# A change to a kernel

A Trainium2 kernel in raw Bass. Each change is traced through the code before it is run; then its result is given, and at the end why.

## The inputs

From the reference program:

~~~python
D_MODEL = 1024
BATCH = 1
SEQ = 1024
DEPTH = 1
DEC_BATCH = 8
DEC_SEQ = 1
PAST_LEN = 1024
PAGE_SIZE = 128
A_HEADS = 4
A_DK = 128
A_DV = 128
A_WIDTH = A_HEADS * A_DK
A_CHUNK = 64
B_WIDTH = 512
B_BLOCKS = 8
B_BW = B_WIDTH // B_BLOCKS
CONV_W = 4
LRU_C = 8.0
C_HEADS = 8
C_KV_HEADS = 2
C_GROUP = C_HEADS // C_KV_HEADS
C_DH = 64
C_WIDTH = C_HEADS * C_DH
CMP_LEN = 32
CMP_STRIDE = 16
SLC_BLK = 64
SLC_TOPN = 16
WINDOW = 512
Q_BLK = 128
SLC_QBLK = 32
ROPE_THETA = 10000.0
ATT_SCALE = C_DH ** -0.5
N_BRANCH = 3
BR_WIDTH = 512
C_KV_COLS = 6 * C_KV_HEADS * C_DH
IN_SIZES = (A_WIDTH, A_WIDTH, A_WIDTH, A_WIDTH, B_WIDTH, B_WIDTH, C_WIDTH, C_KV_COLS, 3 * C_HEADS, C_WIDTH, N_BRANCH * D_MODEL)
N_IN = sum(IN_SIZES)
ALPHA = (2 * DEPTH) ** 0.25
BETA = (8 * DEPTH) ** -0.25
LN_EPS = 1e-5
NEG_INF = -1e30
FORCED_SCORE = 1e9
kernel_name = 'hybrid_hgrn2_rglru_nsa_decoder_step'
~~~

The reference program's inputs, by name, type and shape:

~~~text
x_prompt: float32 [1, 1024, 1024]
x_sample: float32 [8, 1, 1024]
c_prompt: float32 [1, 1024]
c_sample: float32 [8, 1024]
cache_nsa_kv: float32 [1, 80, 128, 4, 2, 64]
page_table: int32 [8, 8]
state_win_kv: float32 [1, 8, 512, 2, 2, 64]
state_hgrn: float32 [1, 8, 4, 128, 128]
state_rglru: float32 [1, 8, 512]
state_conv: float32 [1, 8, 3, 512]
ada_w: float32 [1, 1024, 3072]
ada_b: float32 [1, 3072]
w_in: float32 [1, 1024, 7960]
a_lb: float32 [1, 512]
a_norm_g: float32 [1, 512]
b_conv_w: float32 [1, 4, 512]
b_conv_b: float32 [1, 512]
b_gate_a_w: float32 [1, 8, 64, 64]
b_gate_a_b: float32 [1, 512]
b_gate_x_w: float32 [1, 8, 64, 64]
b_gate_x_b: float32 [1, 512]
b_lambda: float32 [1, 512]
c_cmp_pos: float32 [1, 2, 32, 64]
c_cmp_w1: float32 [1, 2, 2048, 64]
c_cmp_w2: float32 [1, 2, 64, 64]
w_branch: float32 [1, 3, 512, 1024]
w_out: float32 [1, 1024, 1024]
ln_g: float32 [1, 1024]
ln_b: float32 [1, 1024]
~~~

## The kernel

This version passes the check below. Parts that the changes do not touch are left out, as marked.

~~~python
import concourse.bass as bass
from concourse import mybir
F32 = mybir.dt.float32
F32R = mybir.dt.float32r
BF16 = mybir.dt.bfloat16
I32 = mybir.dt.int32
ALU = mybir.AluOpType
ACT = mybir.ActivationFunctionType
AX = mybir.AxisListType.X
MUL, ADD, SUB, MAX, MIN = ALU.mult, ALU.add, ALU.subtract, ALU.max, ALU.min
P = 128
D = 1024
KT = D // P
NS = 8
T = 1024
NT = T // P
TC = NS + T
CH = TC // 3
# ... lines 19 to 36 left out
O_H = 0
# ... lines 38 to 40 left out
O_W = O_RAW + 3 * 1024
O_F = O_W + 8192
# ... lines 43 to 82 left out
class Ring:
    def __init__(self, nc, ctx, name, slots):
        self.full = ctx.enter_context(nc.semaphore(name + "_full"))
        self.free = ctx.enter_context(nc.semaphore(name + "_free"))
# ... lines 87 to 93 left out
    def acquire(self, eng):
        if self.p - self.p0 >= self.pslots:
            eng.wait_ge(self.free, self.p - self.pslots + 1)
        self.p += 1
        return (self.p - self.p0 - 1) % self.pslots
    def take(self, eng):
        self.c += 1
        eng.wait_ge(self.full, self.c)
        return (self.c - self.c0 - 1) % self.cslots
class Steps:
    def __init__(self, eng, own):
        self.eng, self.own, self.n = eng, own, {}
    def fire(self, ins, sem):
        ins.then_inc(sem, 1)
        self.n[sem.name] = self.n.get(sem.name, 0) + 1
        return self.n[sem.name]
    def mark(self, sem):
        self.eng.sem_inc(sem, 1)
        self.n[sem.name] = self.n.get(sem.name, 0) + 1
    def __call__(self, ins, sem=None):
        sem = sem or self.own
        self.eng.wait_ge(sem, self.fire(ins, sem))
# ... lines 116 to 135 left out
U_CZ, U_A, U_G, U_B, U_BG, U_M = 6, 8, 16, 18, 22, 23
U_BR = [U_M + i + (i > 9) for i in range(12)]
U_OUT = [U_M + 10, U_M + 13, U_M + 14, U_M + 15]
GATES = [(n, dt) for n in MERGE for dt in range(8)]
SGATES = range(6, 24)
GCH = 3 * len(SGATES)
# ... lines 142 to 148 stand in the diff
    return plan
GP = gate_chunks()
def attention_units():
    u = []
# ... lines 153 to 166 left out
def scores_due(u):
    def ahead(w):
        return min(w + 2, len(AU) - 1) if w + 2 < len(AU) and AU[w + 2][1] < 4 else min(w + 1, len(AU) - 1)
    first = ahead(u - 1) + 1 if u else 1
    return range(first, ahead(u) + 1)
def layer_program(nc, ctx, a, o):
    def sb(name, off, shape, dt=F32, parts=P):
        n = 1
        for x in shape:
            n *= x
        size = n * (2 if dt == BF16 else 4)
        assert 4 * off + size <= 4 * END, (name, off, size)
        t = nc.alloc_sbuf_tensor_at(name, [parts] + list(shape), dt, offset=BASE + 4 * off)
        return t[tuple([slice(None)] * (len(shape) + 1))]
    def sem(name):
        return ctx.enter_context(nc.semaphore(name))
    ps = ctx.enter_context(nc.psum_tensor("ps", [P, 8, 512], F32))
    H = [sb("h_hi", O_H, [KT, TC], F32R), sb("h_lo", O_H + KT * TC, [KT, TC], F32R)]
    Hf = [x.bitcast(F32) for x in H]
    G = sb("const_g", O_G, [GN])
    ID = G[:, 0:128]
    o_ = O_G + GN
    MOD = sb("mod", o_, [24, 9]); o_ += 216
# ... lines 190 to 203 left out
    halves_before = [0]
    for u in UNITS:
        halves_before.append(halves_before[-1] + u[2])
    halves_plain = halves_before[U_CZ]
    for u in range(U_CZ + 1, len(halves_before)):
        halves_before[u] += len(SGATES)
# ... lines 210 to 213 left out
          for i in range(3)]
    VB = sb("vs_spread", O_RAW + 2048, [NS, P])
    GST = sb("gate_stage", O_RAW + 2048, [2, CH])
    WX = [[sb("wx%d_%s" % (i, x), O_F + 8256 + 4128 * i + 2048 * j, [8, 256], F32R) for j, x in enumerate(("hi", "lo"))]
# ... lines 218 to 226 stand in the diff
        if u in U_OUT:
            return (WS[0], WX[0], WS[1], WX[1])[U_OUT.index(u)]
        return WS[u % 2]
# ... lines 230 to 236 stand in the diff
    PRMR = sb("prmr", o_ + 2048, [P], parts=60)
    CSTR = sb("cstr", o_ + 2176, [W], parts=32)
    MODR = sb("mod_rows", O_F + 16384, [2 * D], parts=9)
    GROW = sb("gate_rows", O_F + 8192, [D], parts=9)
    GBI = sb("gate_bias", O_F + 8192 + 1024, [D], parts=9)
    CT = sb("ct", O_F + 20224 + 1536, [8, 9])
    HRS = sb("hrs", o_ + 2760, [8, 8])
    POSR = sb("posr", o_ + 2832, [2, HD], parts=64)
    KV = sb("kv", O_F, [NT, 768])
    KTT = sb("kt", O_F + 6144, [4, T])
    QRT = sb("qrt", O_F + 10240, [4, T])
    CC = sb("const_c", O_F + 14336, [1792])
    QT = sb("qt", O_F + 16128, [4, T])
    o_ = O_F + 20224
# ... lines 251 to 257 left out
    CGT = sb("cgt", O_F + 5 * 768, [TC], parts=24)
# ... lines 259 to 266 left out
    o_ = O_F
# ... lines 268 to 271 left out
    KST = sb("kst", o_, [T]); o_ += 1024
# ... lines 273 to 275 left out
    assert o_ <= O_F + 16128
    o_ = O_F + 20224
# ... lines 278 to 322 left out
    SGA = sb("sga", o_, [TC]); o_ += TC
# ... lines 324 to 327 left out
    CA = sb("const_a", O_F + 1152 + 5280, [2176])
    STS = sb("sts", O_CS, [NS, P])
    OT = sb("ot", O_CS + 1024, [TC])
    ATT = sb("att", O_CS + 2056, [2, P])
    YH = [sb("y_hi", O_F, [4, TC], F32R), sb("y_lo", O_F + 4 * TC, [4, TC], F32R)]
    o_ = O_F + 8 * TC
    BXP = sb("bxp", o_, [2, 8 + 3 + T]); o_ += 2 * 1040
    BZ = sb("bz", o_, [2, TC]); o_ += 2 * TC
    BU = sb("bu", o_, [2, TC]); o_ += 2 * TC
    BR = sb("br", o_, [TC]); o_ += TC
    BI = sb("bi", o_, [TC]); o_ += TC
    BA = sb("ba", o_, [TC]); o_ += TC
    BT = sb("bt", o_, [TC]); o_ += TC
    BHS = sb("bhs", o_, [TC]); o_ += TC
# ... lines 342 to 345 left out
    YC = [sb("yc_hi", O_H, [4, TC], F32R), sb("yc_lo", O_H + 4 * TC, [4, TC], F32R)]
    ACC = sb("acc", O_F + 8 * TC, [8, TC])
    o_ = O_F + 16 * TC
    TMM = sb("tmm", o_, [CH]); o_ += CH
    YST = sb("yst", o_, [TC * 2]); o_ += 2 * TC
    SGM = [sb("sgm%d" % i, O_CS + TC * i if i < 2 else o_ + TC * (i - 2), [TC]) for i in range(4)]
    o_ += 2 * TC
# ... lines 353 to 355 left out
    XRL = sb("xrl", O_F, [3, D])
    RR = sb("rr", O_F + 3072, [2, D])
    YY = sb("yy", O_F + 5120, [2, D])
    LNG = sb("lng", O_F + 7168, [D])
    LNB = sb("lnb", O_F + 16 * TC, [D])
    BST = sb("bst", O_F + 16 * TC + 1024, [2, 6])
    BAG = sb("bag", O_F + 16 * TC + 1040, [4])
    scratch = [nc.dram_tensor("y_spill%d" % n, [P, 4, TC], F32, kind="Internal").ap() for n in range(2)]
    vs_rows = nc.dram_tensor("vs_rows", [4, NS * P], F32, kind="Internal").ap()
    gate_dram = nc.dram_tensor("gate_spill", [len(GATES), P, TC], F32, kind="Internal").ap()
# ... lines 366 to 372 stand in the diff
    gw_in = [sem("gw_in%d" % i) for i in range(2)]
    pg_in = [sem("pg_in%d" % i) for i in range(2)]
    pgc_in = [sem("pgc_in%d" % i) for i in range(2)]
    sg_in, sg_before = pg_in + pgc_in, [12 * 16 * NS // 2] * 2 + [16 * 16 * NS // 2] * 2
    outs = sem("outs")
    gate_full, gate_free = sem("gate_full"), sem("gate_free")
    gate_out = [sem("gate_out%d" % i) for i in range(2)]
    spilled = sem("spilled")
    half_split = sem("half_split")
    w_used = sem("w_used")
    own = {n: sem("own_" + n) for n in ("act", "dve", "pool")}
    kv_out = []
    def ring(name, slots):
        return Ring(nc, ctx, name, slots)
    ev = {}
    def e(name):
        if name not in ev:
# ... lines 390 to 397 stand in the diff
    ta = ring("ta", 1)
    tv = ring("tv", 1)
    sa = ring("sa", 1)
    sv, base = tr, {}
    pz = ring("pz", 4)
    tz = tq
    pq = ring("pq", 2)
    pf = ring("pf", 2)
    y_sent = [sem("y_sent%d" % i) for i in range(2)]
# ... lines 407 to 413 left out
    def yc_transposes(pe, t):
        pe.wait_ge(e("yc_tok"), t)
        b = tz.acquire(pe)
        for i in range(4):
            last = nc.tensor.transpose(ps[:, 4 + b, P * i:P * i + P], YTK[:, (t - 1) % 2, P * i:P * i + P], ID)
        last.then_inc(tz.full, 1)
    def yc_out(act, st, t):
        q = tz.take(act)
# ... lines 422 to 431 left out
    out_order = [(0, 0), (1, 0), (0, 1), (1, 1)] + [(t, half) for t in range(2, 9) for half in range(2)]
    block = ctx.enter_context(nc.Block())
    @block.sync
    def _(sp):
# ... lines 436 to 439 left out
        for k, src in ((0, a["c_sample"]), (8, a["c_prompt"])):
            sp.dma_start(C9[k:k + src.shape[0], :], src).then_inc(ld["g"], 16)
        sp.dma_start(G, const_g).then_inc(ld["g"], 16)
        r = 0
        for n in ("ada_b", "a_norm_g", "b_conv_w", "b_conv_b", "b_gate_a_b", "b_gate_x_b", "b_lambda"):
            src = a[n]
            src = (src[0] if len(src.shape) == 2 else src[0].rearrange("w c -> (w c)")).rearrange("(j p) -> j p", p=P)
            sp.dma_start(PRMR[r:r + src.shape[0], :], src).then_inc(ld["g"], 16)
            r += src.shape[0]
        sp.dma_start(CSTR[0:24, :], a["state_conv"][0].rearrange("b w c -> (b w) c")).then_inc(ld["g"], 16)
        sp.dma_start(CSTR[24:32, :], a["state_rglru"][0]).then_inc(ld["g"], 16)
        for h in range(2):
            sp.dma_start(POSR[:, h, :], a["c_cmp_pos"][0].rearrange("c j d -> (c j) d")).then_inc(ld["g"], 16)
# ... lines 453 to 466 stand in the diff
            n = half[0]
            half[0] += 1
            if n >= 3:
                sp.wait_ge(half_split, n - 2 if n < raw_two else n - 1)
            c = 0
            for col, w in runs:
                if name.startswith("br"):
                    src = a["w_branch"][0, int(name[2])].rearrange("(k p) n -> p k n", p=P)[:, :, col:col + w]
                elif name == "out":
                    src = a["w_out"][0].rearrange("(k p) n -> p k n", p=P)[:, 4 * hf:4 * hf + 4, col:col + w]
                else:
                    src = win.rearrange("(k p) n -> p k n", p=P)[:, 4 * hf:4 * hf + 4, col:col + w]
                sp.dma_start(RAW[:, raw_slot(n), :, c:c + w], src).then_inc(raw_in[raw_slot(n)], 16)
                c += w
# ... lines 481 to 492 stand in the diff
            load_unit(u)
        sp.wait_ge(e("gate_row"), 1)
        sp.dma_start(gate_rows, GROW).then_inc(adw_in[0], 16)
        for u in range(4, 6):
            load_unit(u)
        def load_w1(c, sem_):
            for h in range(2):
                hp = slice(64 * h, 64 * h + 64)
# ... lines 501 to 511 left out
        load_w1(1, ld["w1"])
        sp.wait_ge(e("w1_zero"), 3)
        for h in range(2):
            hp = slice(64 * h, 64 * h + 64)
            for c in range(2):
                sp.dma_start(W2B[hp, c, hp], a["c_cmp_w2"][0, c]).then_inc(ld["w1"], 16)
        sp.dma_start(KP[0:1, :], a["page_table"].rearrange("b (o n) -> o (b n)", o=1)).then_inc(ld["cc"], 16)
# ... lines 519 to 524 left out
        def load_gate_weights(f):
            n, dt = GATES[SGATES[f]]
# ... lines 527 to 534 left out
        def load_more_gate_weights(upto):
            while gl[0] < min(upto, len(SGATES)):
                load_gate_weights(gl[0])
                gl[0] += 1
        sp.wait_ge(e("s4_start"), 1)
        sp.wait_ge(ld["cc"], 32)
# ... lines 541 to 543 left out
        for b in range(NS):
# ... lines 545 to 549 left out
            for j in range(8):
                rows = page(j)
                hp = slice(64 * (j % 2), 64 * (j % 2) + 64)
                for par in range(2):
                    dst = PGC[hp, b % 2, j // 2, :].rearrange("q (x par d) -> q par x d", x=4, par=2)[:, par]
                    src = rows.rearrange("o (q par) c -> q par (o c)", par=2)[:, par, 0:256].rearrange("q (x d) -> q x d", x=4)
                    sp.dma_start(dst, src).then_inc(pgc_in[b % 2], 16)
            if b == 0:
                for c in range(2):
# ... lines 559 to 565 stand in the diff
                sp.dma_start(PG[:, b % 2, j, :], page(j).rearrange("o p c -> p (o c)")[:, 256:512]).then_inc(pg_in[b % 2], 16)
            wv = swin[b].rearrange("(t p) c -> p t c", p=P)
            sp.dma_start(WR[1:P, b % 2, 0, :], wv[1:P, 0, :]).then_inc(pg_in[b % 2], 16)
            sp.dma_start(WR[:, b % 2, 1:4, :], wv[:, 1:4, :]).then_inc(pg_in[b % 2], 16)
            sp.dma_start(WR[0:1, b % 2, 0, :], CS[b:b + 1, 1024:1280]).then_inc(pg_in[b % 2], 16)
            sp.dma_start(NVR[:, b % 2, :], CS[b:b + 1, 896:1024]).then_inc(pg_in[b % 2], 16)
# ... lines 572 to 579 stand in the diff
            out_dma(win_s[b, 0:511, :], swin[b, 1:512, :])
        load_unit(U_A)
        load_half(U_A + 1, 0)
        sp.wait_ge(e("yc_done"), 1)
        sp.dma_start(scratch[0], YF).then_inc(spilled, 16)
        sp.dma_start(CA, const_a).then_inc(ld["cc"], 16)
        load_half(U_A + 1, 1)
        def head_out(h):
# ... lines 588 to 594 left out
            if h < 3:
                sp.dma_start(STS, a["state_hgrn"][0, :, h + 1].rearrange("b k v -> k b v")).then_inc(ld["sts"], 16)
        sp.dma_start(STS, a["state_hgrn"][0, :, 0].rearrange("b k v -> k b v")).then_inc(ld["sts"], 16)
        for h in range(1, 4):
            load_unit(U_A + 2 * h)
            load_half(U_A + 2 * h + 1, 0)
            if h >= 2:
                head_out(h - 2)
            load_half(U_A + 2 * h + 1, 1)
        load_unit(U_G)
        head_out(2)
        load_unit(U_G + 1)
        load_unit(U_B)
        load_half(U_B + 1, 0)
        sp.wait_ge(gate_out[1], 16 * (GCH // 2) + 64)
        head_out(3)
        load_half(U_B + 1, 1)
        for j in range(4):
            if j >= 2:
                load_unit(U_B + j)
# ... lines 615 to 617 left out
            for x, n in enumerate(("b_gate_a_w", "b_gate_x_w")):
                for q in range(2):
                    hp = slice(64 * q, 64 * q + 64)
# ... lines 621 to 636 left out
        def y_in(m, hf):
# ... lines 638 to 640 left out
            sp.dma_start(YST, scratch[m - 1][:, 2 * hf:2 * hf + 2].rearrange("p c t -> p (c t)")).then_inc(ld["x"], 16)
# ... lines 642 to 657 left out
        sp.wait_ge(adw_in[0], 80)
        sp.dma_start(GB, gate_rows[8:9].to_broadcast([P, D])).then_inc(ld["g"], 16)
        sp.dma_start(GSR, gate_rows).then_inc(ld["g"], 16)
        sp.wait_ge(e("y_used"), 3)
        for t in (LNG, a["ln_g"]), (LNB, a["ln_b"]):
            sp.dma_start(t[0], t[1][0:1].to_broadcast([P, D])).then_inc(ld["g"], 16)
        load_half(U_OUT[3], 0)
        load_half(U_OUT[3], 1)
        for t in range(9):
            if t >= 3:
                sp.wait_ge(e("x_used"), t - 2)
            if t:
                sp.dma_start(XRL[:, t % 3], xv[:, t - 1]).then_inc(adw_in[t % 3], 16)
            else:
                sp.dma_start(XRL[0:8, 0], a["x_sample"].rearrange("b t d -> (b t) d")).then_inc(adw_in[0], 16)
# ... lines 673 to 680 left out
    def _(pool):
        st = Steps(pool, own["pool"])
# ... lines 683 to 735 left out
        pool.wait_ge(gate_full, GCH - 3)
        split_unit(U_CZ)
        pool.wait_ge(gate_full, GCH)
# ... lines 739 to 765 left out
        def sample_states(h):
# ... lines 767 to 769 left out
            pool.wait_ge(ld["sts"], 16 * (h + 1))
            st(nc.gpsimd.tensor_tensor(STS, STS, decay.unsqueeze(2).to_broadcast([P, NS, P]), MUL))
            pool.wait_ge(vb_in, vs_before + 16 * (h + 1))
# ... lines 773 to 802 left out
    def _(pe):
        mm = nc.tensor.matmul
        def split_product(out, wt, ht, ks, wcols, hcols, w_is_lhs):
            last = None
            n = len(ks)
            for i, k in enumerate(ks):
                for j, (x, y) in enumerate(((0, 0), (0, 1), (1, 0))):
                    wa, ha = wt[x][:, k, wcols], ht[y][:, k, hcols]
                    l, r = (wa, ha) if w_is_lhs else (ha, wa)
                    last = mm(out, lhsT=l, rhs=r, start=(i == 0 and j == 0), stop=(i == n - 1 and j == 2))
            return last
        def weights(u):
            pe.wait_ge(half_split, halves_before[u + 1])
        def drain(*rings):
            for r in rings:
                if r.p:
                    pe.wait_ge(r.free, r.p)
        pe.wait_ge(ld["g"], (2 + 1 + 7 + 2 + 2) * 16)
        nc.tensor.transpose(ps[:, 7, 0:60], PRMR, ID[0:60, 0:60])
        for j in range(4):
            nc.tensor.transpose(ps[:, 7, 64 + 32 * j:96 + 32 * j], CSTR[:, P * j:P * j + P], ID[0:32, 0:32])
        for k in range(8):
            last = nc.tensor.transpose(ps[:, 7, 192 + 9 * k:201 + 9 * k], C9[:, P * k:P * k + P], ID[0:9, 0:9])
        last = nc.tensor.transpose(ps[:, 7, 448:512], POSR.rearrange("p h d -> p (h d)"), ID[0:64, 0:64])
        last.then_inc(e("cols_psum"), 1)
        pe.wait_ge(e("ct_ready"), 1)
        def modulation(i):
            pe.wait_ge(adw_in[i % 4], 16 * (i // 4 + 1))
            if i >= 2:
                pe.wait_ge(e("mod_row"), i - 1)
            for k in range(8):
                last = mm(ps[0:9, 4 + i % 2, 0:256], lhsT=CT[:, k, :], rhs=ADW[:, i % 4, k, :], start=(k == 0), stop=(k == 7))
            last.then_inc(e("ada_used"), 1)
        def modulation_columns(i):
            pe.wait_ge(e("mod_row"), i + 1)
            for j in (2 * i, 2 * i + 1):
                last = nc.tensor.transpose(ps[:, 6, 9 * j:9 * j + 9], MODR[:, P * j:P * j + P], ID[0:9, 0:9])
            last.then_inc(e("cols_psum"), 1)
        for i in range(8):
            modulation(i)
# ... lines 843 to 861 stand in the diff
        def transpose_q(t):
            pe.wait_ge(e("q_tok"), t)
            b = tq.acquire(pe)
            for i in range(4):
                last = nc.tensor.transpose(ps[:, 4 + b, P * i:P * i + P], QTOK[:, P * i:P * i + P], ID)
            last.then_inc(tq.full, 1)
            pe.wait_ge(e("q_roped"), t)
            b = tr.acquire(pe)
            for i in range(4):
                last = nc.tensor.transpose(ps[:, 6 + b, P * i:P * i + P], QRTOK[:, P * i:P * i + P], ID)
# ... lines 872 to 887 stand in the diff
                b = tq.acquire(pe)
                for i in range(2):
                    last = nc.tensor.transpose(ps[:, 4 + b, P * i:P * i + P], KV[:, t - 1, P * i:P * i + P], ID)
                last.then_inc(tq.full, 1)
            else:
                c = 256 if u == 4 else 512
                pe.wait_ge(e("k_roped"), 8 * (u - 4) + t)
                b = tr.acquire(pe)
                nc.tensor.transpose(ps[:, 6 + b, 0:P], KV[:, t - 1, c:c + P], ID).then_inc(tr.full, 1)
        for j in range(2):
            b = p1.acquire(pe)
            for x in range(2):
                pe.wait_ge(adw_in[2 * j + x], 48)
                for k in range(8):
                    last = mm(ps[0:9, b, 256 * x:256 * x + 256], lhsT=CT[:, k, :], rhs=ADG[:, 2 * j + x, k, :], start=(k == 0), stop=(k == 7))
            last.then_inc(p1.full, 1)
        weights(2)
        for c in range(3):
            b = p1.acquire(pe)
            last = split_product(ps[:, b, 0:CH], wslot(2), H, range(8), slice(0, P), slice(CH * c, CH * c + CH), True)
# ... lines 908 to 913 stand in the diff
            c0, n = (0, NS) if t == 0 else (NS + P * (t - 1), P)
            last = nc.tensor.transpose(ps[0:n, b, 24 * t:24 * t + 24], CGT[:, c0:c0 + n], ID[0:24, 0:24])
        last.then_inc(p1.full, 1)
        for u in range(3, 6):
            weights(u)
            for t in range(9):
                b = p1.acquire(pe)
                last = split_product(ps[:, b, 0:256], wslot(u), H, range(8), slice(0, 256), tok_cols(t), False)
                last.then_inc(p1.full, 1)
                if t >= 2:
                    transpose_k(u, t - 1)
            pe.wait_ge(p1.full, p1.p)
            pe.sem_inc(w_used, 1)
            transpose_k(u, 8)
        drain(p1, tq, tr)
        for c in range(2):
            if c:
                pe.wait_ge(ld["w1"], (2 + 4) * 16)
# ... lines 932 to 968 left out
        def transposes(u):
            k, t, hh, g, k0, n = AU[u]
            pe.wait_ge(e("p_exp"), u + 1)
            for c in range(0, n, 4):
# ... lines 973 to 977 left out
                last.then_inc(rg.full, 1)
# ... lines 979 to 1011 left out
        def gates(b, i):
            for n in GP.get((b, i), ()):
# ... lines 1014 to 1016 left out
                if n:
                    pe.wait_ge(gate_free, n)
                split_product(ps[:, 1, 0:CH], WG[f % 3], H, range(8), slice(0, P), slice(CH * c, CH * c + CH), True).then_inc(gate_full, 1)
# ... lines 1020 to 1025 left out
        nc.tensor.transpose(ps[:, 2, 128:136], CS[:, 768:896], ID[0:8, 0:8]).then_inc(e("q_cols"), 1)
        pe.wait_ge(e("q_bd"), 1)
        def page_transposes(b, groups):
# ... lines 1029 to 1034 left out
            for i in groups:
# ... lines 1036 to 1040 left out
                last.then_inc(rg.full, 1)
# ... lines 1042 to 1056 left out
        pe.wait_ge(ld["w1"], (2 + 4 + 6) * 16)
# ... lines 1058 to 1060 left out
        for b in range(NS):
# ... lines 1062 to 1074 left out
            for g in range(2):
                gc = slice(64 * g, 64 * g + NCMP)
# ... lines 1077 to 1098 left out
            nc.tensor.transpose(ps[0:NCMP, 7, 404:412], PCS[:, 1:1 + NCMP], ID[0:8, 0:8])
            for i in range(8):
                nc.tensor.transpose(ps[:, 7, 412 + 8 * i:420 + 8 * i], SRW[:, P * i:P * i + P], ID[0:8, 0:8])
            nc.tensor.transpose(ps[0:1, 7, 476:484], SRW[:, 1024:1025], ID[0:8, 0:8])
            for i in range(3):
                nc.tensor.transpose(ps[:, 7, 484 + 8 * i:492 + 8 * i], PW8[:, P * i:P * i + P], ID[0:8, 0:8])
            nc.tensor.transpose(ps[:, 6, 0:8], PW8[:, 384:512], ID[0:8, 0:8]).then_inc(e("s_pt"), 1)
# ... lines 1106 to 1111 left out
            for i in range(4):
                last = mm(ps[:, 6, 24:32], lhsT=WR[:, s, i, P:2 * P], rhs=PTS[:, 80 + 8 * i:88 + 8 * i], start=(i == 0), stop=(i == 3))
            last.then_inc(e("s_pv"), 1)
            gates(b, 9)
# ... lines 1116 to 1127 stand in the diff
        pe.wait_ge(pz.full, 9)
        pe.sem_inc(w_used, 2)
        yc_transposes(pe, 8)
        pe.wait_ge(e("cs_cz"), 1)
        mm(ps[0:64, 6, 0:512], lhsT=G[0:8, GE8:GE8 + 64], rhs=CS[:, 1304:1816], start=True, stop=True)
        mm(ps[0:64, 7, 0:24], lhsT=G[0:8, GE8:GE8 + 64], rhs=CS[:, 1280:1304], start=True, stop=True)
        for i in range(3):
            last = nc.tensor.transpose(ps[0:64, 7, 32 + P * i:32 + P * i + P], OTS[:, i, :], ID)
# ... lines 1136 to 1141 left out
        drain(pz, tz)
        def feature_group(rg, bank0, wt, wcols):
            for c in range(3):
                b = rg.acquire(pe)
                last = split_product(ps[:, bank0 + b, 0:CH], wt, H, range(8), wcols, slice(CH * c, CH * c + CH), True)
                last.then_inc(rg.full, 1)
        def a_group(h, i):
            u = U_A + 2 * h + i // 6
            if i % 6 == 0:
                weights(u)
            if i < 3 or (i >= 6 and h % 2):
                b, rg = pq.acquire(pe), pq
                last = split_product(ps[:, b, 0:CH], wslot(u), H, range(8), slice(P, 2 * P) if i >= 9 else slice(0, P),
                                     slice(CH * (i % 3), CH * (i % 3) + CH), True)
            elif i < 6:
                b, rg = pf.acquire(pe), pf
                last = split_product(ps[:, 3 + b, 0:CH], wslot(u), H, range(8), slice(P, 2 * P),
                                     slice(CH * (i % 3), CH * (i % 3) + CH), True)
            else:
                b, rg = pf.acquire(pe), pf
                for x, t in enumerate([0] if i == 6 else [2 * i - 13, 2 * i - 12]):
                    last = split_product(ps[:, 3 + b, 256 * x:256 * x + 256], wslot(u), H, range(8), slice(0, 256), tok_cols(t), False)
            last.then_inc(rg.full, 1)
            if i == 5 or i == 11 - (h + 1) % 2:
                pe.wait_ge(rg.full, rg.p)
                pe.sem_inc(w_used, 1)
        def a_gate(i):
            u = U_G + i // 6
            if i % 6 == 0:
                weights(u)
            b = pf.acquire(pe)
            x, c = i % 6 // 3, i % 3
            split_product(ps[:, 3 + b, 0:CH], wslot(u), H, range(8), slice(P * x, P * x + P),
                          slice(CH * c, CH * c + CH), True).then_inc(pf.full, 1)
            if i % 6 == 5:
                pe.wait_ge(pf.full, pf.p)
                pe.sem_inc(w_used, 1)
        natt = [0]
        def a_levels(h, c):
# ... lines 1181 to 1186 left out
            cc = slice(P * (c % 2), P * (c % 2) + P)
# ... lines 1188 to 1191 left out
            mm(ps[:, 6, 384:512], lhsT=XQ[:, q % 2, 9, cc], rhs=S["q"][:, tc], start=True, stop=True).then_inc(e("att_full"), 1)
# ... lines 1193 to 1195 left out
            nc.tensor.transpose(ps[:, 2, 0:P], XQ[:, q % 2, 8, cc], ID).then_inc(e("kot_full"), 1)
        def a_output(h, c):
# ... lines 1198 to 1200 left out
            cc = slice(P * (c % 2), P * (c % 2) + P)
# ... lines 1202 to 1218 left out
        def a_norm(h):
            for c in range(3):
# ... lines 1221 to 1223 left out
                mm(ps[:, 3 + b, 0:CH], lhsT=ONES, rhs=SGA[:, CH * c:CH * c + CH], start=True, stop=True).then_inc(pf.full, 1)
# ... lines 1225 to 1245 left out
        drain(pq, pf)
# ... lines 1247 to 1250 left out
        def columns_out(j):
            pe.wait_ge(e("oc_cols"), j + 1)
            nc.tensor.transpose(ps[0:20, 6, P * j:P * j + P], OCO[:, j % 2, 0:20], ID).then_inc(e("oc_rows"), 1)
        for j in range(5):
# ... lines 1255 to 1257 left out
            if j:
                pe.wait_ge(gw_in[(j - 1) % 2], 64 * ((j + 1) // 2))
                pe.wait_ge(e("u_ready"), j)
                for x in range(2):
                    for c in range(3):
# ... lines 1263 to 1265 left out
                        last.then_inc(ta.full, 1)
            if j < 4:
                feature_group(act3, 0, wslot(U_B + j), slice(P, 2 * P))
            else:
                weights(U_BG)
                for x in range(2):
                    feature_group(act3, 0, wslot(U_BG), slice(P * x, P * x + P))
                    base["sg%d" % x] = act3.p
            pe.wait_ge(act3.full, act3.p)
# ... lines 1275 to 1277 left out
        drain(act3, ta)
        tv.restart_filling(8)
        for m in range(3):
            for dp in range(4):
                u = U_BR[4 * m + dp]
                yt = YC if m == 1 else YH
                weights(u)
# ... lines 1285 to 1288 left out
                for x in range(2):
                    for c in range(3):
                        b = tv.acquire(pe)
                        last = split_product(ps[:, b, 0:CH], wslot(u), yt, range(4), slice(P * x, P * x + P),
                                             slice(CH * c, CH * c + CH), True)
                        last.then_inc(tv.full, 1)
                pe.wait_ge(tv.full, tv.p)
# ... lines 1296 to 1298 left out
        drain(tv)
        tv.restart_filling(4)
        pe.wait_ge(e("acc_low"), 8)
        for t, half in out_order:
            b = tv.acquire(pe)
            for q in (2 * half, 2 * half + 1):
                if t == 0:
                    weights(U_OUT[q])
                last = split_product(ps[:, b, 256 * (q % 2):256 * (q % 2) + 256], wslot(U_OUT[q]), H, range(8), slice(0, 256), tok_cols(t), False)
            last.then_inc(tv.full, 1)
    @block.scalar
    def _(act):
        st = Steps(act, own["act"])
        A = nc.scalar.activation
        CP = ACT.Copy
        act.wait_ge(e("ct_ready"), 1)
        st(A(LN[:, 16:20], PRM[:, 56:60], ACT.Abs))
# ... lines 1316 to 1334 stand in the diff
                src = ps[:, b, :].rearrange("p (g h d) -> p g h d", g=2, h=4)
                dst = QTOK.rearrange("p (h g d) -> p g h d", g=2, h=4)
                st(A(dst, src, CP), e("q_tok"))
                st.mark(p1.free)
# ... lines 1339 to 1356 stand in the diff
        for u in range(3, 6):
            c = (u - 3) * 256
            for t in range(9):
                b = p1.take(act)
                if t == 0:
                    st(A(CS[:, 512 + c:768 + c], ps[0:8, b, 0:256], CP), p1.free)
                else:
                    st(A(KV[:, t - 1, c:c + 256], ps[:, b, 0:256], CP), e("kv_tok"))
                    st.mark(p1.free)
# ... lines 1366 to 1370 left out
        for c in range(2):
            act.wait_ge(e("hid"), c + 1)
            for h in range(2):
                hp = slice(64 * h, 64 * h + 64)
                ins = A(HKV[hp, c, 64 * h:64 * h + NCMP], ps[hp, 1 + c, 0:NCMP], ACT.Gelu_apprx_tanh, bias=PB[hp, c:c + 1])
                st(ins, e("hid_gelu") if h else None)
        def exps(u):
# ... lines 1378 to 1381 left out
            if k == 0:
                st(A(PR[:, u % 3, 0:512], SC, ACT.Exp, scale=SCALE), e("p_exp"))
            else:
                s = score_banks(u)[0]
                src = ps[:, s:s + 2, :].rearrange("p b c -> p (b c)")[:, 0:P * n]
                st(A(PR[:, u % 3, 0:P * n], src, ACT.Exp, bias=NM[:, u % 4:u % 4 + 1], scale=SCALE,
                     accum_out=SM[:, t % 2, 8 * k + 2 * hh + g:8 * k + 2 * hh + g + 1]), e("p_exp"))
        def ta_out(u):
            n = min(4, AU[u][5])
            ta.take(act)
            if u >= 2:
                act.wait_ge(e("pv_done"), u - 1)
            st(A(PT[:, u % 2, 0:P * n], ps[:, 4, 0:P * n], CP), ta.free)
# ... lines 1395 to 1408 left out
        def gates(b, i):
            for n in GP.get((b, i), ()):
                f, c, s = n // 3, n % 3, n % 2
                act.wait_ge(gate_full, n + 1)
                if n >= 2:
                    act.wait_ge(gate_out[s], 16 * (n // 2))
                st(A(GST[:, s], ps[:, 1, 0:CH], ACT.Tanh, scale=0.5), gate_free)
                act.dma_start(gate_dram[SGATES[f]][:, CH * c:CH * c + CH], GST[:, s]).then_inc(gate_out[s], 16)
# ... lines 1417 to 1461 left out
        for t in range(9):
            act.wait_ge(pz.full, t + 1)
# ... lines 1464 to 1476 left out
        def a_group(h, i):
            S = AS[h % 2]
            c = i % 3
            cc = slice(CH * c, CH * c + CH)
            if i < 3 or (i >= 6 and h % 2):
                n = a_product(h, i)
                act.wait_ge(pq.full, n + 1)
# ... lines 1484 to 1499 left out
            else:
                b = pf.take(act)
                if i == 6:
                    for hh in range(2):
                        vs = AV[(h + hh) % 3]["vs"]
                        st(A(vs, ps[0:8, 3 + b, P * hh:P * hh + P], CP), pf.free if hh else None)
                        act.dma_start(vs_rows[h + hh].rearrange("(b v) -> b v", b=NS), vs).then_inc(vs_out, 16)
# ... lines 1507 to 1510 left out
        def a_gate(i):
# ... lines 1512 to 1517 left out
            if c == 2:
                act.dma_start(gate_dram[2 + i // 3], dst).then_inc(gate_out[1], 16)
# ... lines 1520 to 1551 left out
        def a_sample(h):
            if h:
                act.wait_ge(e("sts_done"), h)
            else:
                act.wait_ge(half_split, raw_two)
                for i in range(2):
                    act.wait_ge(gate_out[i], 16 * (GCH // 2))
            act.wait_ge(vs_out, vs_before + 32 * (h // 2 + 1))
            act.dma_start(VB.rearrange("p b v -> p (b v)"), vs_rows[h:h + 1].to_broadcast([P, NS * P])).then_inc(vb_in, 16)
# ... lines 1561 to 1580 left out
        for j in range(5):
# ... lines 1582 to 1612 left out
            if j < 4:
                for c in range(3):
                    b = act3.take(act)
                    st(A(BZ[:, j % 2, CH * c:CH * c + CH], ps[:, b, 0:CH], CP), act3.free)
            if j:
                act.wait_ge(e("b_om"), jj + 1)
                st(A(BT, BT, ACT.Sqrt, scale=2.0))
# ... lines 1620 to 1623 left out
        for d in range(8):
            act.wait_ge(e("sg_used"), 16 + d + 1)
            st(A(H[0][:, d], ACC[:, d], CP, scale=0.5), e("acc_high"))
        for t in range(9):
            act.wait_ge(e("var_ready"), t + 1)
            st(A(LN[:, 8 + t % 2:9 + t % 2], BAG[:, 1:2], ACT.Sqrt, bias=G[:, GEPS:GEPS + 1]), e("sd_ready"))
    @block.vector
    def _(v):
        st = Steps(v, own["dve"])
        V = nc.vector
        tt, ts, stt, cp = V.tensor_tensor, V.tensor_scalar, V.scalar_tensor_tensor, V.tensor_copy
# ... lines 1635 to 1647 left out
        for i in range(8):
            v.wait_ge(e("ada_used"), i + 1)
            st(cp(MODR[:, 256 * i:256 * i + 256], ps[0:9, 4 + i % 2, 0:256]), e("mod_row"))
        v.wait_ge(e("cols_psum"), 9)
        st(tt(MOD[:, 0:16, :], ps[:, 6, 0:144].rearrange("p (j c) -> p j c", c=9), bc(PRM[:, 0:16].unsqueeze(2), [P, 16, 9]), ADD))
        st(V.tensor_scalar_add(MOD[:, 8:16, :], MOD[:, 8:16, :], 1.0), e("mod_ready"))
        v.wait_ge(e("cols_psum"), 10)
        st(tt(HRS, ps[:, 7, 320:384].rearrange("p (d b) -> p d b", d=8), MOD[:, 8:16, 0:8], MUL))
# ... lines 1656 to 1666 stand in the diff
            ta_ = RTA[0:parts, 0:64 * n].rearrange("p (h d) -> p h d", d=HD)
            tb_ = RTB[0:parts, 0:64 * n].rearrange("p (h d) -> p h d", d=HD)
            tab = tab.unsqueeze(1)
            st(tt(ta_, x, bc(tab[:, :, 0:64], [parts, n, 64]), MUL))
# ... lines 1671 to 1673 left out
        def qr_out(t):
            q = tr.take(v)
            st(cp(QRT[:, :, P * (t - 1):P * t], ps[:, 6 + q, :].rearrange("p (h c) -> p h c", h=4)), tr.free)
        v.wait_ge(ld["cc"], 16)
        for t in range(1, 9):
            v.wait_ge(e("q_tok"), t)
            if t >= 2:
                v.wait_ge(tr.full, t - 1)
# ... lines 1682 to 1688 left out
        v.wait_ge(adw_in[0], 64)
        st(tt(GROW, GROW, GBI, ADD), e("gate_row"))
        v.wait_ge(adw_in[0], 80)
        for u in (4, 5):
            c = 256 * (u - 3)
            def kr_out(t):
                q = tr.take(v)
# ... lines 1696 to 1707 left out
        st.mark(e("kv_done"))
        for c in range(2):
            if c:
                v.wait_ge(ld["w1"], (2 + 4) * 16)
# ... lines 1712 to 1868 left out
        for t in range(1, 9):
            v.wait_ge(e("z_sig"), t)
            if t >= 3:
                v.wait_ge(tz.full, base["tz"] + t - 2)
# ... lines 1873 to 1897 left out
        v.wait_ge(ld["cc"], 48)
# ... lines 1899 to 1902 left out
        def a_group(h, i):
            S = AS[h % 2]
            c = i % 3
            cc = slice(CH * c, CH * c + CH)
# ... lines 1907 to 1920 left out
        def a_factors(h, q):
# ... lines 1922 to 1924 left out
            for i in range(8):
# ... lines 1926 to 1932 left out
                xv = x.rearrange("p (n two m) -> p n two m", two=2, m=m)[:, :, 1, :]
# ... lines 1934 to 1989 left out
        def b_conv(j):
# ... lines 1991 to 1996 left out
            for i in (1, 2, 3):
                st(stt(up, in0=xp[:, i:i + T], scalar=cw[i], in1=up, op0=MUL, op1=ADD))
# ... lines 1999 to 2005 left out
        def b_recurrence(j):
# ... lines 2007 to 2014 left out
            st(V.tensor_tensor_scan(BHS[:, NS:TC], BA[:, NS:TC], BI[:, NS:TC], 0.0, MUL, ADD))
# ... lines 2016 to 2018 left out
            st(tt(YH[1][:, j], BA, YH[0][:, j].bitcast(F32), SUB))
            oc = OCO[:, s]
            st(cp(oc[:, 0:8], BXP[:, s, 0:8]))
            st(cp(oc[:, 8:11], BXP[:, s, 8 + T:11 + T]))
            st(cp(oc[:, 11:12], BHS[:, TC - 1:TC]))
# ... lines 2024 to 2026 left out
            st.mark(e("oc_cols"))
            st.mark(e("b_done"))
# ... lines 2029 to 2034 left out
        st.mark(e("oc_done"))
        st.mark(e("y_split"))
        tv.restart_emptying(8)
        n = 0
        def y_split(m, hf):
            if m == 1:
                v.wait_ge(w_used, U_M)
# ... lines 2042 to 2048 stand in the diff
                st(tt(dst[1][:, 2 * hf + i], src, dst[0][:, 2 * hf + i].bitcast(F32), SUB))
            st.mark(e("yst_used"))
            if hf:
                st.mark(e("y_split"))
        def acc_low(d):
            v.wait_ge(e("acc_high"), d + 1)
            st(stt(H[1][:, d], in0=ACC[:, d], scalar=0.5, in1=Hf[0][:, d], op0=MUL, op1=SUB), e("acc_low"))
        for m in range(3):
            for dt in range(8):
                if m < 2 and dt in (2, 5):
                    y_split(m + 1, dt // 5)
                if n < 2:
                    v.wait_ge(act3.free, base["sg%d" % n])
                else:
                    v.wait_ge(sg_in[n % 4], sg_before[n % 4] + 16 * (n // 4 + n % 4 // 2))
                for c in range(3):
                    b = tv.take(v)
                    cc = slice(CH * c, CH * c + CH)
                    dst = ACC[:, dt, cc] if m == 0 else TMM
                    st(stt(dst, in0=SGM[n % 4][:, cc], scalar=1.0, in1=ps[:, b, 0:CH], op0=ADD, op1=MUL), tv.free)
                    if m:
                        st(tt(ACC[:, dt, cc], ACC[:, dt, cc], TMM, ADD))
                st.mark(e("sg_used"))
# ... lines 2072 to 2075 left out
        v.wait_ge(ld["g"], 14 * 16 + 64)
        tv.restart_emptying(4)
        v.wait_ge(e("y_used"), 3)
        def gated(t, half):
            r = P if t else NS
            gate = GB if t else GSR[0:8]
            b = tv.take(v)
            hc = slice(512 * half, 512 * half + 512)
            st(tt(RR[0:r, t % 2][:, hc], gate[:, hc], ps[0:r, b, :], MUL), tv.free)
        for t, half in out_order[:3]:
            gated(t, half)
        for t in range(9):
# ... lines 2088 to 2094 left out
            v.wait_ge(adw_in[t % 3], (80 if t % 3 == 0 else 48) + 16 * (t // 3 + 1))
# ... lines 2096 to 2136 left out
~~~

## The check

Each version is built for the chip and then run in the instruction-level simulator with its race detector on. The run must end, and the outputs must be finite and agree with the reference within bounds. A version can fail by a data race, a semaphore race, a deadlock, NaN or inf, wrong values, a read of memory that it has not written, or a refusal by the build. The simulator fills memory that was never written with NaN and refuses most reads of bytes that still belong to an earlier tile. The race detector takes semaphore waits and drains, with what follows from them, as order. Queue order serves between TensorE's matmuls and transposes, except in the row-tile case below; on another engine it does not order a compute instruction's write after an earlier compute instruction's read, whatever the distance. It also counts as data races, when nothing orders them, two engines on one PSUM bank and 32-partition quadrant, reads included; two matmuls from different row tiles of one tiling mode into one bank and quadrant; and two Pool instructions in which different Q7 cores both read or both write the same 16 partitions, the cores being counted from each operand's start partition. A wait on an engine's compute instruction covers its earlier compute instructions. Most reads of SBUF or PSUM bytes last written under another tensor's name are refused, padding included.

## Change 1, to the kernel above

~~~diff
--- before.py
+++ after.py
@@ -142,7 +142,7 @@
 def gate_chunks():
     plan, n = {}, 0
     for key, count in ([(("start", 0), 2), (("start", 1), 2)]
-                       + [((b, i), 1) for b in range(NS) for i in ((2, 3, 4, 6, 7, 8) if b < NS - 1 else range(1, 9))]):
+                       + [((b, i), 1) for b in range(NS) for i in ((2, 3, 4, 6, 7) if b == NS - 1 else (1, 2, 3, 4, 6, 7, 8) if b % 2 else (2, 3, 4, 6, 7, 8))]):
         plan[key] = range(n, n + count)
         n += count
     assert n == GCH
@@ -218,9 +218,9 @@
           for i in range(2)]
     WB = [[sb("wb%d_%s" % (i, x), O_W + 4096 + 2048 * i + 1024 * j, [4, 256], F32R) for j, x in enumerate(("hi", "lo"))]
           for i in range(2)]
-    raw_two = halves_before[U_A]
+    raw_two = halves_before[U_CZ] + len(SGATES)
     def raw_slot(n):
-        return n % 3 if n < raw_two else (n - raw_two + 1) % 2
+        return n % 3 if n < raw_two else (n - raw_two) % 2
     def wslot(u):
         if u in U_BR:
             return WB[U_BR.index(u) % 2]
@@ -230,7 +230,7 @@
     XIN = sb("xin", O_F, [NT, D])
     ADW = sb("adw", O_F + 8192, [4, 8, 256])
     ADG = sb("adg", O_F, [4, 8, 256])
-    HRAW = sb("hraw", O_F + 16384, [2, T])
+    HRAW = sb("hraw", O_F + 16384, [4, 512])
     o_ = O_F + 18432
     XS = sb("xs", o_, [D], parts=NS)
     C9 = sb("c9", o_ + 1024, [D], parts=9)
@@ -366,7 +366,7 @@
     gate_rows = nc.dram_tensor("gate_rows_dram", [9, D], F32, kind="Internal").ap()
     win = a["w_in"][0]
     const_g, const_c, const_a = a["const_g"], a["const_c"], a["const_a"]
-    ld = {n: sem("ld_" + n) for n in ("g", "x", "cc", "w1", "sts")}
+    ld = {n: sem("ld_" + n) for n in ("g", "x", "x2", "cc", "w1", "sts")}
     adw_in = [sem("adw_in%d" % i) for i in range(4)]
     w1_first, w1_before = adw_in[3], 48
     raw_in = [sem("raw_in%d" % i) for i in range(3)]
@@ -390,8 +390,8 @@
             ev[name] = sem(name)
         return ev[name]
     act3 = ring("xt", 4)
-    hraw_ring = ring("hraw", 2)
-    vs_out, vb_in, vs_before = hraw_ring.full, hraw_ring.free, 8
+    hraw_ring = ring("hraw", 4)
+    vs_out, vb_in, vs_before = hraw_ring.full, hraw_ring.free, 16
     p1 = ring("p1", 4)
     tq = ring("tq", 2)
     tr = ring("tr", 2)
@@ -453,14 +453,6 @@
         sp.dma_start(XS, a["x_sample"].rearrange("b t d -> (b t) d")).then_inc(ld["x"], 16)
         adv = a["ada_w"][0].rearrange("(k p) n -> p k n", p=P)
         xv = a["x_prompt"][0].rearrange("(t p) d -> p t d", p=P)
-        for i in range(8):
-            if i >= 4:
-                sp.wait_ge(e("ada_used"), i - 3)
-            sp.dma_start(ADW[:, i % 4], adv[:, :, 256 * i:256 * i + 256]).then_inc(adw_in[i % 4], 16)
-            if i < 4:
-                sp.dma_start(XIN[:, i], xv[:, i]).then_inc(ld["x"], 16)
-        for i in range(4, 8):
-            sp.dma_start(XIN[:, i], xv[:, i]).then_inc(ld["x"], 16)
         half = [0]
         def load_half(u, hf):
             name, runs, nh = UNITS[u]
@@ -481,12 +473,21 @@
         def load_unit(u):
             for hf in range(UNITS[u][2]):
                 load_half(u, hf)
-        load_unit(0)
-        load_unit(1)
+        for i in range(8):
+            if i >= 4:
+                sp.wait_ge(e("ada_used"), i - 3)
+            sp.dma_start(ADW[:, i % 4], adv[:, :, 256 * i:256 * i + 256]).then_inc(adw_in[i % 4], 16)
+            if i < 4:
+                sp.dma_start(XIN[:, i], xv[:, i]).then_inc(ld["x"], 16)
+            elif i < 7:
+                load_half((i - 4) // 2, (i - 4) % 2)
+        for i in range(4, 8):
+            sp.dma_start(XIN[:, i], xv[:, i]).then_inc(ld["x2"], 16)
+        load_half(1, 1)
         sp.wait_ge(act3.full, 16)
         for i in range(4):
             sp.dma_start(ADG[:, i], adv[:, :, 2 * D + 256 * i:2 * D + 256 * i + 256]).then_inc(adw_in[i], 16)
-        sp.wait_ge(e("h_ready"), 1)
+        sp.wait_ge(e("h_ready"), 2)
         sp.dma_start(GBI, a["ada_b"][0:1, 2 * D:3 * D].to_broadcast([9, D])).then_inc(adw_in[0], 16)
         sp.dma_start(CC, const_c).then_inc(ld["cc"], 16)
         for u in range(2, 4):
@@ -559,7 +560,7 @@
                     for x in range(2):
                         sp.dma_start(W1S[:, c, :, x, :], a["c_cmp_w1"][0, c, 1024 * x:1024 * x + 1024].rearrange("(j p) o -> p j o", p=P)).then_inc(ld["w1"], 16)
                     sp.dma_start(W2S[:, c], a["c_cmp_w2"][0, c]).then_inc(ld["w1"], 16)
-            load_more_gate_weights(2 * b + 3)
+            load_more_gate_weights(2 * b + 3 + (b >= 3))
             if b >= 2:
                 sp.wait_ge(e("s_pv"), b - 1)
             for j in range(8):
@@ -572,8 +573,6 @@
         load_more_gate_weights(len(SGATES))
         sp.wait_ge(half_split, halves_plain + len(SGATES))
         half[0] += len(SGATES)
-        for i in range(2):
-            sp.wait_ge(gate_out[i], 16 * (GCH // 2))
         for u in range(U_CZ, U_A):
             load_unit(u)
         for b in range(NS):
@@ -843,19 +842,22 @@
             if i:
                 modulation_columns(i - 1)
         modulation_columns(7)
-        pe.wait_ge(ld["x"], 9 * 16)
+        pe.wait_ge(ld["x"], 5 * 16)
         for d in range(8):
             dc = slice(P * d, P * d + P)
             last = nc.tensor.transpose(ps[:, 7, 320 + 8 * d:328 + 8 * d], XS[:, dc], ID[0:8, 0:8])
         last.then_inc(e("cols_psum"), 1)
+        def x_columns(hf, d):
+            b = act3.acquire(pe) + 4 * hf
+            for t in range(4):
+                last = nc.tensor.transpose(ps[:, b, P * t:P * t + P], XIN[:, 4 * hf + t, P * d:P * d + P], ID)
+            last.then_inc(act3.full, 1)
         for d in range(8):
-            dc = slice(P * d, P * d + P)
-            for hf in range(2):
-                b = act3.acquire(pe)
-                for t in range(4):
-                    last = nc.tensor.transpose(ps[:, b, P * t:P * t + P], XIN[:, 4 * hf + t, dc], ID)
-                last.then_inc(act3.full, 1)
-        drain(act3)
+            x_columns(0, d)
+        pe.wait_ge(ld["x2"], 4 * 16)
+        pe.wait_ge(hraw_ring.free, 1)
+        for d in range(4):
+            x_columns(1, d)
         pe.wait_ge(e("h_ready"), 1)
         def tok_cols(t):
             return slice(0, P) if t == 0 else slice(NS + P * (t - 1), NS + P * t)
@@ -872,16 +874,22 @@
             last.then_inc(tr.full, 1)
         weights(1)
         for t in range(9):
+            if t == 2:
+                drain(act3)
+            if t == 5:
+                pe.wait_ge(e("h_ready"), 2)
             b = p1.acquire(pe)
             for half in range(2):
                 last = split_product(ps[:, b, 256 * half:256 * half + 256], wslot(half), H, range(8),
                                      slice(0, 256), tok_cols(t), False)
             last.then_inc(p1.full, 1)
+            if t < 2:
+                x_columns(1, 4 + 2 * t)
+                x_columns(1, 5 + 2 * t)
             if t >= 2:
                 transpose_q(t - 1)
         pe.wait_ge(p1.full, 9)
         pe.sem_inc(w_used, 2)
-        transpose_q(8)
         def transpose_k(u, t):
             if u == 3:
                 pe.wait_ge(e("kv_tok"), t)
@@ -908,6 +916,7 @@
             last.then_inc(p1.full, 1)
         pe.wait_ge(p1.full, p1.p)
         pe.sem_inc(w_used, 1)
+        transpose_q(8)
         pe.wait_ge(p1.free, p1.p)
         b = p1.acquire(pe)
         for t in range(9):
@@ -1116,12 +1125,21 @@
         pe.wait_ge(e("s_ots"), NS)
         tz.restart_filling(2)
         base["tz"] = tz.p
+        pe.wait_ge(gate_free, GCH)
+        def cz(b, t, half):
+            return split_product(ps[:, b, 256 * half:256 * half + 256], wslot(U_CZ + half), H, range(8), slice(0, 256), tok_cols(t), False)
+        weights(U_CZ)
+        first = [pz.acquire(pe) for t in range(4)]
+        for t in range(4):
+            cz(first[t], t, 0)
         weights(U_CZ + 1)
         for t in range(9):
-            b = pz.acquire(pe)
-            for half in range(2):
-                last = split_product(ps[:, b, 256 * half:256 * half + 256], wslot(U_CZ + half), H, range(8),
-                                     slice(0, 256), tok_cols(t), False)
+            if t < 4:
+                last = cz(first[t], t, 1)
+            else:
+                b = pz.acquire(pe)
+                for half in range(2):
+                    last = cz(b, t, half)
             last.then_inc(pz.full, 1)
             if t >= 2:
                 yc_transposes(pe, t - 1)
@@ -1316,19 +1334,21 @@
         st(A(LN[:, 16:20], LN[:, 16:20], ACT.Exp, scale=-1.0))
         st(A(LN[:, 16:20], LN[:, 16:20], ACT.Ln, bias=1.0), e("lam_ln"))
         act.wait_ge(e("mod_ready"), 1)
-        for d in range(8):
+        def h_rows(hf, d):
             s = hraw_ring.acquire(act)
-            for hf in range(2):
-                b = act3.take(act)
-                st(A(HRAW[:, s, 512 * hf:512 * hf + 512], ps[:, b, :], ACT.Identity, bias=MOD[:, d, 8:9], scale=MOD[:, 8 + d, 8:9]), act3.free)
+            b = act3.take(act) + 4 * hf
+            st(A(HRAW[:, s], ps[:, b, :], ACT.Identity, bias=MOD[:, d, 8:9], scale=MOD[:, 8 + d, 8:9]), act3.free)
             st.mark(hraw_ring.full)
+        for hf in range(2):
+            for d in range(8):
+                h_rows(hf, d)
         for t in range(9):
             b = p1.take(act)
             if t == 0:
                 st(A(CS[:, 0:512], ps[0:8, b, :], CP), p1.free)
             else:
                 if t == 1:
-                    act.wait_ge(e("h_ready"), 1)
+                    act.wait_ge(e("h_ready"), 2)
                 if t >= 2:
                     act.wait_ge(e("q_roped"), t - 1)
                     act.wait_ge(tq.full, t - 1)
@@ -1339,18 +1359,17 @@
             if t >= 2:
                 q = tq.take(act)
                 st(A(QT[:, :, P * (t - 2):P * (t - 1)], ps[:, 4 + q, :].rearrange("p (h c) -> p h c", h=4), CP), tq.free)
-        q = tq.take(act)
-        st(A(QT[:, :, P * 7:P * 8], ps[:, 4 + q, :].rearrange("p (h c) -> p h c", h=4), CP), tq.free)
         def k_out(t):
             q = tq.take(act)
             st(A(KTT[:, 0:2, P * (t - 1):P * t], ps[:, 4 + q, 0:256].rearrange("p (h c) -> p h c", h=2), CP), tq.free)
-        act.wait_ge(e("h_ready"), 1)
         for j in range(2):
             b = p1.take(act)
             st(A(GROW[:, 512 * j:512 * j + 512], ps[0:9, b, :], CP), p1.free)
         for c in range(3):
             b = p1.take(act)
             st(A(CGT[:, CH * c:CH * c + CH], ps[0:24, b, 0:CH], CP), p1.free)
+        q = tq.take(act)
+        st(A(QT[:, :, P * 7:P * 8], ps[:, 4 + q, :].rearrange("p (h c) -> p h c", h=4), CP), tq.free)
         b = p1.take(act)
         st(A(CS[:, 1280:1304], ps[0:8, b, 0:24], CP))
         st(A(G3, ps[:, b, 24:216].rearrange("p (t c) -> p t c", t=8), ACT.Sigmoid), p1.free)
@@ -1656,11 +1675,13 @@
         st(tt(HRS, HRS, MOD[:, 0:8, 0:8], ADD))
         st(cp(H[0][:, :, 0:8], HRS))
         st(tt(H[1][:, :, 0:8], HRS, Hf[0][:, :, 0:8], SUB))
-        for d in range(8):
-            s = hraw_ring.take(v)
-            st(cp(H[0][:, d, NS:TC], HRAW[:, s, :]))
-            st(tt(H[1][:, d, NS:TC], HRAW[:, s, :], Hf[0][:, d, NS:TC], SUB), hraw_ring.free)
-        st.mark(e("h_ready"))
+        for hf in range(2):
+            hc = slice(NS + 512 * hf, NS + 512 * hf + 512)
+            for d in range(8):
+                s = hraw_ring.take(v)
+                st(cp(H[0][:, d, hc], HRAW[:, s]))
+                st(tt(H[1][:, d, hc], HRAW[:, s], Hf[0][:, d, hc], SUB), hraw_ring.free)
+            st.mark(e("h_ready"))
         def rope(dst, src, tab, n, sem_, parts=P):
             x = src.rearrange("p (h d) -> p h d", d=HD)
             y = dst.rearrange("p (h d) -> p h d", d=HD)
@@ -2042,7 +2063,7 @@
             else:
                 v.wait_ge(e("y_used"), 1)
             dst = YC if m == 1 else YH
-            v.wait_ge(ld["x"], 9 * 16 + 16 * (2 * (m - 1) + hf + 1))
+            v.wait_ge(ld["x"], 5 * 16 + 16 * (2 * (m - 1) + hf + 1))
             for i in range(2):
                 src = YST[:, TC * i:TC * i + TC]
                 st(cp(dst[0][:, 2 * hf + i], src))
~~~

### Trace

1. The hunks in order.
 - `gate_chunks`: the (b,i) plan of chunks.
 - `raw_two`, `raw_slot`: RAW slots 0 to 2 and `raw_in`.
 - `HRAW`: [2,1024] becomes [4,512].
 - `ld`: new semaphore "x2".
 - `hraw_ring`: 4 slots, `vs_before` 16.
 - sp: ADW, XIN and weight halves interleaved; `h_ready` wait raised to 2.
 - sp: gate-weight limit `+ (b >= 3)`; `gate_out` waits dropped before U_CZ.
 - PE: `x_columns`, banks 0-3 then 4-7; the tail of the x transposes moves into the q loop; `transpose_q(8)` moves.
 - PE: U_CZ products split by half over four `pz` banks.
 - act: `h_rows` by half; last QT copy later.
 - DVE: H built by half, `h_ready` marked twice; y wait 5*16.

2. Chunk count: 4 start chunks; b = 0,2,4,6 give 6 each (24); b = 1,3,5 give 7 each (21); b = 7 gives 5. The total is 54 = 3*18 = `GCH`, so the assert holds. Position 1 was already a key for b = 7. Both `gates` bodies look the plan up with `GP.get`, so PE and act follow the same n.

3. Are the gate weights loaded before PE needs them? Chunks end after b at 10, 17, 23, 30, 36, 43, 49, 54, so the highest f is 3, 5, 7, 9, 11, 14, 16, 17. The sp iteration b+1 loads up to 5, 7, 10, 12, 14, 16, 18, so f at most 4, 6, 9, 11, 13, 15, 17 for b = 0 to 6. Each covers its need; b = 7 is covered by 18. That load precedes `sp.wait_ge(e("s_pv"), b - 1)` of its own iteration, so it asks little of PE. At b = 5 the old limits would also have given f = 14 in iteration 6, the exact need. The waits in `load_gate_weights` and the pool splitting loop are left out. If a load of f needs f-2 split and that needs f-5 consumed, iteration 7 (f = 17) needs chunk 39, in b = 5, which PE reaches on the loads of iterations up to 6. No cycle shows.

4. RAW slots. `halves_before[U_CZ]` is not raised by the loop starting at `U_CZ + 1`. With two halves each for units 0 to 5 it is 12, so `raw_two` = 30, the index of the first U_CZ half. Halves 30 to 33 take slots 0,1,0,1 and U_A starts with 34 in slot 0. The wait is `n - 1`: half 32 waits for 31 splits, so half 30 is done; half 34 waits for 33. Half 30 comes after `sp.wait_ge(half_split, halves_plain + len(SGATES))` = 30, so every gate half is split. The readers' `raw_in` counts are left out.

5. Does dropping the `gate_out` waits expose GST? GST lies at `O_RAW + 2048`, slot 2, and U_CZ now uses only slots 0 and 1. The next writer of slot 2 is the VB DMA. It waits `half_split` 30 and both `gate_out` at 432 in `a_sample(0)`. Slot 2 has no weight half after n = 11. The later gate_dram readers on sp keep the order transitively: act's wait, then its later ring frees, PE's `w_used`, the splits, `half_split`. Closed.

6. U_CZ products: banks 0-3 are acquired with p = 0..3 and no wait. Bank 1 was the gate bank, and `pe.wait_ge(gate_free, GCH)` follows act's last read of it. The former order came from the DMA after that same act instruction, so no other act read loses its cover; `s_ots` stays. Half 0 is a finished group in columns 0:256. Half 1 starts with `start` in the same bank; by the Trainium skill's PSUM page that clears bits, not data, and half 0 never accumulates again. Then t = 4 acquires with free >= 1. `pz.full` totals 9. `weights(U_CZ)` waits 32, `weights(U_CZ+1)` 34.

7. Loads at the front. `ld["x"]` gets XS plus four XIN = 80, `x2` gets 64; PE waits 5*16 and 4*16. DVE's later base is 5*16. Halves 0, 1, 2 go out at i = 4, 5, 6 without a split wait. Half 3 waits `half_split` 1, behind no act3 count. `load_half` is defined above the moved loop.

8. PSUM for x. Half 0 uses p = 0..7, banks 0-3. For half 1, p = 8..11 go to banks 4-7. Are the modulation banks still being read? `hraw_ring.free` 1 comes from DVE after its MODR copies, MOD (bank 6) and HRS (bank 7, columns 320:384), each made through `st`. Earlier readers of bank 7 are left out. Before the product t = 0 in bank 0, the acquire at p = 11 waited free >= 8, so act has read all of half 0. After t = 0, p = 12 and 13 need free 9 and 10; after t = 1, p = 14 and 15. At t = 2 `drain(act3)` waits 16, before `transpose_q(1)` writes banks 4 and 6.

9. Can this block? act runs 16 `h_rows` before any `p1.take`. It needs act3.full 16, which needs the products t = 0 and 1. These need weights(1), `h_ready` 1, act3.free up to 10 and p1 slots 0 and 1, free at the start. sp loads half (1,1) before `sp.wait_ge(act3.full, 16)`. DVE takes 16 hraw entries and waits for nothing else. No cycle in the printed lines; that the splitting of units 0 and 1 waits for no later event is left out.

10. HRAW ring: entry 4 waits free 1, entry 15 waits free 12. The slot is (count-1)%4 on both sides. Full and free both end at 16 = `vs_before`. Size is 2048 words as before. MODR shares these bytes, but act writes after `mod_ready`, which follows the last transpose of MODR.

11. Does PE read H early? t = 0 reads columns 0:128, t = 4 reads 392:520, and half 0 ends at 8+512 = 520. t = 5 starts at 520, behind `h_ready` 2. DVE's second-half writes are disjoint columns.

12. Overwrites: ADG over XIN waits act3.full 16, all transposes complete. QT (O_F+16128 on) overlaps HRAW and XS, and QTOK's place is left out; act waits `h_ready` 2 at t = 1 before either. Only `CS[:, 0:512]` at t = 0 is written earlier than before. Its declaration is left out, though the name `O_CS` points outside the O_F scratch. sp's GBI and CC loads wait `h_ready` 2, after ADW's readers.

13. `transpose_q(8)`: its tq acquire needs free 6, and act's q loop gives 7. act now takes GROW (2), CGT (3), then tq 8; PE issues in that order, then waits p1.free 14, which act reaches before that take. DVE's last q transpose waits for PE's unit 2, which sp loads before `gate_row`. Unit 2's slot is released by `w_used` 2. No cycle. CT, read by the GROW matmuls, was already live through the loop.

14. Weighing: no fault is met in the printed lines. The riskiest new access is the half-1 transposes into banks 4-7, closed by `pe.wait_ge(hraw_ring.free, 1)` and, towards tq and tr, by `drain(act3)` at t = 2. What remains is in left-out lines: the pool's splitting order, any pool wait on `h_ready` 1, and the place of CS. The forecast is a pass.

Verdict before the run: it passes the check (chance of passing: 80 in 100).

### Result

The version passed the check. It also gave the right result on a Trainium2 chip.

## Why change 1 passed

A near version failed with a data race:

~~~text
PsumBankConflict: PSUM bank conflict (core 0): PE WRITE(ps) and the earlier Activation READ(ps) both use PSUM bank 1, partitions 0-31, and nothing orders them: the earlier instruction is Activation instruction #549 and engine PE is only synchronized with Activation instructions through #547.
Prior Instruction I-17469 : ACT Activation wait:S[gate_out1]>=416 out=[dt.float32@gate_stage_78_set+344:[[688, 128], [1, 344]]] in=[dt.float32@ps_set+512:[[4096, 128], [1, 344]], 0, 0.5, 0] func=ActivationFunctionType.Tanh  update:S[gate_free]++1
[cut]
~~~

From that version to this one:

~~~diff
--- before.py
+++ after.py
@@ -1126,10 +1126,19 @@
         tz.restart_filling(2)
         base["tz"] = tz.p
+        pe.wait_ge(gate_free, GCH)
+        def cz(b, t, half):
+            return split_product(ps[:, b, 256 * half:256 * half + 256], wslot(U_CZ + half), H, range(8), slice(0, 256), tok_cols(t), False)
+        weights(U_CZ)
+        first = [pz.acquire(pe) for t in range(4)]
+        for t in range(4):
+            cz(first[t], t, 0)
         weights(U_CZ + 1)
         for t in range(9):
-            b = pz.acquire(pe)
-            for half in range(2):
-                last = split_product(ps[:, b, 256 * half:256 * half + 256], wslot(U_CZ + half), H, range(8),
-                                     slice(0, 256), tok_cols(t), False)
+            if t < 4:
+                last = cz(first[t], t, 1)
+            else:
+                b = pz.acquire(pe)
+                for half in range(2):
+                    last = cz(b, t, half)
             last.then_inc(pz.full, 1)
             if t >= 2:
@@ -2055,5 +2064,5 @@
                 v.wait_ge(e("y_used"), 1)
             dst = YC if m == 1 else YH
-            v.wait_ge(ld["x"], 9 * 16 + 16 * (2 * (m - 1) + hf + 1))
+            v.wait_ge(ld["x"], 5 * 16 + 16 * (2 * (m - 1) + hf + 1))
             for i in range(2):
                 src = YST[:, TC * i:TC * i + TC]
~~~

The weak spot is bank 1 at the start of the U_CZ products. The gate chunks are computed in `ps[:, 1, 0:CH]` and read there by the scalar engine's Tanh. The `pz` ring starts at bank 0 and its first four acquires wait for nothing, so its second slot is bank 1.

In the kernel before the change, sp waited `gate_out[i], 16 * (GCH // 2)` before loading U_CZ. Each of those DMAs follows its Tanh, so load, split and `weights` carried the order to PE. Change 1 drops that wait.

The near version shows the gap. It lacks `pe.wait_ge(gate_free, GCH)`. The diff also splits the first four products by half and lowers the base of DVE's `ld["x"]` wait from 9*16 to 5*16, which the move of four XIN loads to `x2` requires; neither of these orders PE after the Tanh. Its message names a Tanh reading `ps_set+512`, bank 1, waiting for `gate_out1` at 416 = 16 * 26. That is n = 53, the last of 54 chunks. PE is synchronized with Activation only through #547, and the read is #549. The PE instruction is not printed; it is likely the `pz` product for t = 1.

In this version `gate_free` reaches 54 only after that Tanh, and PE waits for it before any U_CZ product. The rule that two engines on one bank and 32-partition quadrant need an order comes from the check and the message; the Trainium skill's PSUM page states it too, as a hardware error that the chip does not arbitrate. The near version on a chip: not run.

The trace in hindsight. The forecast was right. Step 6 decided it: it names bank 1 as the gate bank, cites `pe.wait_ge(gate_free, GCH)`, and sees that the former order came from the DMA behind the same instruction. Step 14 ranked the `x_columns` transposes as riskiest instead; their order does hold in the printed lines, except that the earlier readers of bank 7 are left out. Recounted: 54 chunks, free 8 at p = 11, columns ending at 520, p1.free 14. Steps 3, 4, 5, 8, 9, 12 and 13 rest partly on left-out lines: the earlier readers of bank 7, the splitting order, the halves per unit, "Slot 2 has no weight half after n = 11", the later gate readers, and the place of CS. The passing run settles these for the simulator, and the right result on a chip is reported separately.

To carry over. When a DMA-completion wait is removed from the load path, check what it ordered indirectly: here it also kept PE's next ring off a PSUM bank that the scalar engine was still reading, and in this version a direct wait on the reader's semaphore replaced it.
